# A change to a kernel

A Trainium2 kernel in raw Bass. Each change is traced through the code before it is run; then its result is given, and at the end why.

## The inputs

From the reference program:

~~~python
D_MODEL = 2048
BATCH = 1
SEQ = 256
DEPTH = 2
CHUNK = 64
N_MIXERS = 2
N_ATTN_LAYERS = (DEPTH + 1) // 2
N_SGU_LAYERS = DEPTH // 2
HEAD_DIM = 64
N_HEADS = D_MODEL // HEAD_DIM
N_KV_HEADS = 4
GROUP = N_HEADS // N_KV_HEADS
Q_WIDTH = N_HEADS * HEAD_DIM
KV_WIDTH = N_KV_HEADS * HEAD_DIM
QKV_WIDTH = Q_WIDTH + 2 * KV_WIDTH
WINDOW = 128
WINDOW_CHUNKS = WINDOW // CHUNK
BAND = WINDOW_CHUNKS * CHUNK
ROT_DIM = HEAD_DIM // 4
ROPE_THETA = 500000.0
NEG_INF = -1e30
SGU_BLOCK = 128
SGU_WIDTH = D_MODEL
SGU_GROUPS = 8
SGU_GROUP_DIM = SGU_WIDTH // SGU_GROUPS
D_FF = 4 * D_MODEL
NORM_EPS = 1e-6
POS_OFFSET_MAX = 65536
kernel_name = "hybrid_swa_sink_gmlp_trunk"
_drawn_inputs = setup_inputs
def setup_inputs(seed: int = 0) -> dict:
    key = jax.random.key(seed)
    ks = jax.random.split(key, 16)
    f32 = jnp.float32
    x = jax.random.normal(ks[0], (BATCH, SEQ, D_MODEL), f32)
    offsets = jax.random.randint(ks[1], (BATCH, 1), 0, POS_OFFSET_MAX, dtype=jnp.int32)
    positions = offsets + jnp.arange(SEQ, dtype=jnp.int32)[None, :]
    norm_gains = 1.0 + 0.05 * jax.random.normal(ks[2], (DEPTH, 4, D_MODEL), f32)
    attn_w_qkv = jax.random.normal(ks[3], (N_ATTN_LAYERS, D_MODEL, QKV_WIDTH), f32) * D_MODEL ** -0.5
    attn_w_o = jax.random.normal(ks[4], (N_ATTN_LAYERS, Q_WIDTH, D_MODEL), f32) * Q_WIDTH ** -0.5
    attn_sinks = jax.random.normal(ks[5], (N_ATTN_LAYERS, N_HEADS), f32)
    sgu_w_in = jax.random.normal(ks[6], (N_SGU_LAYERS, D_MODEL, 2 * SGU_WIDTH), f32) * D_MODEL ** -0.5
    sgu_ln_g = 1.0 + 0.05 * jax.random.normal(ks[7], (N_SGU_LAYERS, SGU_WIDTH), f32)
    sgu_ln_b = 0.02 * jax.random.normal(ks[8], (N_SGU_LAYERS, SGU_WIDTH), f32)
    sgu_w_s = jax.random.normal(ks[9], (N_SGU_LAYERS, SGU_GROUPS, SGU_BLOCK, SGU_BLOCK), f32) * SGU_BLOCK ** -0.5
    sgu_b_s = 0.1 * jax.random.normal(ks[10], (N_SGU_LAYERS, SGU_GROUPS, SGU_BLOCK), f32)
    sgu_w_out = jax.random.normal(ks[11], (N_SGU_LAYERS, SGU_WIDTH, D_MODEL), f32) * SGU_WIDTH ** -0.5
    mlp_w_up = jax.random.normal(ks[12], (DEPTH, D_MODEL, D_FF), f32) * D_MODEL ** -0.5
    mlp_w_down = jax.random.normal(ks[13], (DEPTH, D_FF, D_MODEL), f32) * D_FF ** -0.5
    return {"x": x, "positions": positions, "norm_gains": norm_gains,
            "attn_w_qkv": attn_w_qkv, "attn_w_o": attn_w_o, "attn_sinks": attn_sinks,
            "sgu_w_in": sgu_w_in, "sgu_ln_g": sgu_ln_g, "sgu_ln_b": sgu_ln_b,
            "sgu_w_s": sgu_w_s, "sgu_b_s": sgu_b_s, "sgu_w_out": sgu_w_out,
            "mlp_w_up": mlp_w_up, "mlp_w_down": mlp_w_down}
def setup_inputs(seed=0):
    import zlib
    import numpy as np
    out = dict(_drawn_inputs(seed))
    spreads = {}
    factors = {'attn_sinks': 6.809, 'sgu_ln_b': 5.769}
    for name, (base, spread) in spreads.items():
        noise = np.random.default_rng([zlib.crc32(name.encode()), seed]).standard_normal(out[name].shape)
        drawn = base * np.exp(spread * noise) if base else spread * noise
        out[name] = __import__('jax').numpy.asarray(drawn.astype(out[name].dtype))
    for name, factor in factors.items():
        out[name] = (out[name] * factor).astype(out[name].dtype)
    return out
~~~

## The kernel

This version passes the check below. Parts that the changes do not touch are left out, as marked.

~~~python
import math
from contextlib import ExitStack, contextmanager
import numpy as np
import concourse.bass as bass
from concourse import mybir
F32 = mybir.dt.float32
F32R = mybir.dt.float32r
I32 = mybir.dt.int32
ALU = mybir.AluOpType
ACT = mybir.ActivationFunctionType
AX_X = mybir.AxisListType.X
P = 128
SEQ = 256
TOK = SEQ // P
D = 2048
KB = D // P
COL = 512
NB = D // COL
SLAB_KB = 2
# ... lines 20 to 23 left out
PAIRS = KB // SLAB_KB // 2
QUARTERS = 4
HEADS, HD, KVH = 32, 64, 4
# ... lines 27 to 38 left out
X_PARTS = [(0,), (1,)] + [(2 * i, 2 * i + 1) for i in range(1, KB // SLAB_KB)]
# ... lines 40 to 58 left out
        self.eng, self.sem, self.n = eng, sem, 0
# ... lines 60 to 65 left out
        before = self.n
# ... lines 67 to 70 left out
def trunk(nc, x, x_cols, pos_cols, gains, gain_cols_in, w_qkv, w_o, sinks, w_in, ln_g, ln_b, w_s_turned, b_s_cols, w_out,
          w_up, w_down, out):
    ctx = ExitStack()
    with ctx:
        def sb(name, shape, dt=F32):
            return ctx.enter_context(nc.sbuf_tensor(name, shape, dt))
        def bank(name):
            return ctx.enter_context(nc.psum_tensor(name, [P, COL], F32))
        def sem(name):
            return ctx.enter_context(nc.semaphore(name))
        h = sb("h", [P, TOK, D])
        y = sb("y", [P, TOK, D])
        a_hi = sb("a_hi", [P, KB, SEQ], F32R)
        a_lo = sb("a_lo", [P, KB, SEQ], F32R)
        b_hi = sb("b_hi", [P, KB, SEQ], F32R)
        b_lo = sb("b_lo", [P, KB, SEQ], F32R)
        w_raw = sb("w_raw", [P, RAW_SLOTS, SLAB])
        w_hi = sb("w_hi", [P, SLOTS, SLAB], F32R)
        w_lo = sb("w_lo", [P, SLOTS, SLAB], F32R)
        gain = sb("gain", [P, D])
        s = sb("s", [P, TOK, COL])
        work = sb("work", [P, 3072])
# ... lines 93 to 98 stand in the diff
        sum_sq = sb("sum_sq", [P, TOK])
        mean_sq = sb("mean_sq", [P, TOK])
        root = sb("root", [P, TOK])
        r_in = sb("r_in", [P, TOK])
# ... lines 103 to 123 left out
        xT = yf[:, :].rearrange("p (k n) -> p k n", k=KB)
# ... lines 125 to 128 left out
        probs = [buf[:, 0:1024].rearrange("p (b n) -> p b n", b=2) for buf in (work, gain)]
# ... lines 130 to 132 left out
        s_first = y[:, :, 0:COL]
        sT = work[:, 0:4 * SEQ].rearrange("p (k n) -> p k n", k=4)
        lnb = work[:, 0:D]
        wsT = work[:, D:D + SG * P].rearrange("p (g n) -> p g n", g=SG)
        acc = [bank("acc0"), bank("acc1")]
        tb = [bank("t0"), bank("t1")]
        scores = ctx.enter_context(nc.psum_tensor("scores", [P, 2, COL], F32))
# ... lines 140 to 146 stand in the diff
        part_landed = sem("part_landed")
        x_hi = sem("x_hi")
        x_lo = sem("x_lo")
        part_hi = sem("part_hi")
# ... lines 151 to 155 left out
        row_landed = [sem(f"row_landed{i}") for i in range(6)]
# ... lines 157 to 163 left out
        half_done = sem("half_done")
        acc_free = sem("acc_free")
# ... lines 166 to 168 left out
        h_ready = sem("h_ready")
        squared = sem("squared")
        s_turned = sem("s_turned")
        b_hi_made = sem("b_hi_made")
# ... lines 173 to 178 stand in the diff
        norm_done = sem("norm_done")
        angles_made = sem("angles_made")
        sincos_made = sem("sincos_made")
        qkv_evac = sem("qkv_evac")
# ... lines 183 to 199 left out
        ws_masked = sem("ws_masked")
# ... lines 201 to 207 left out
        def at_least(eng, sem_, value):
            if not isinstance(value, int) or value > 0:
                eng.wait_ge(sem_, value)
        def product_done(eng, blk, t):
            if t == 0:
                eng.wait_ge(half_done, blk + 1)
            else:
                eng.wait_ge(slab_used, (blk + 1) * (2 * PAIRS))
# ... lines 216 to 227 left out
        def _(sp):
            def load_x(n):
                kb = slice(X_PARTS[n][0], X_PARTS[n][-1] + 1)
                sp.dma_start(xT[:, kb, :], x_cols[:, kb, :]).then_inc(x_landed[n], 16)
# ... lines 232 to 263 left out
            with sp.Fori(1, NB) as j:
                load_block(j + B_Q, w_qkv[0], j * COL)
            with sp.Fori(0, NB) as j:
                load_block(j + B_WO, w_o[0], j * COL)
            load_mlp(B_MLP0, 0)
            with sp.Fori(0, NB) as j:
                load_block(j + B_V, w_in[0], j * COL + D)
            with sp.Fori(0, NB) as j:
                load_block(j + B_U, w_in[0], j * COL)
            with sp.Fori(0, NB) as j:
                load_block(j + B_OUT, w_out[0], j * COL)
            load_mlp(B_MLP1, 1)
            for n in range(UNITS):
                t, c = n // NB, n % NB
                f = slice(c * COL, (c + 1) * COL)
# ... lines 279 to 282 left out
        def _(pool):
            nc.gpsimd.memset(ident[:, :], 0.0).then_inc(consts_made, 1)
            pool.wait_ge(consts_made, 1)
            nc.gpsimd.affine_select(out=ident[:, :], in_=ident[:, :], compare_op=ALU.not_equal, fill=1.0,
                                    base=0, pattern=[[-1, P]], channel_multiplier=1).then_inc(consts_made, 1)
            for i in range(HALF):
                f = float(np.float32(THETA) ** np.float32(-2.0 * i / ROT))
# ... lines 290 to 316 stand in the diff
                    pe.wait_ge(lo_made, blk * (2 * PAIRS) + (i + 1))
                for k in parts:
                    kb = i * SLAB_KB + k
# ... lines 320 to 338 stand in the diff
                at_least(pe, t_lo, (use0 + n - 1) * 4)
                for k in range(4):
# ... lines 341 to 355 stand in the diff
                zeros = b_hi[:, 0:2, :].rearrange("p k n -> p (k n)")
                for _ in range(count):
                    nc.tensor.matmul(ob[1][:, :], lhsT=zeros[:, 0:P], rhs=zeros, start=True, stop=True)
            def kv_block():
                w1, w2 = w_hi[:, 0, 0:COL], w_lo[:, 0, 0:COL]
                tok = [slice(t * P, (t + 1) * P) for t in range(TOK)]
                pe.wait_ge(x_hi, 1)
                pe.wait_ge(part_hi, 1)
                for t in range(TOK):
                    nc.tensor.matmul(sc[t], lhsT=a_hi[:, 0, tok[t]], rhs=w1, start=True, stop=False)
                pe.wait_ge(x_lo, 1)
                for t in range(TOK):
                    nc.tensor.matmul(sc[t], lhsT=a_lo[:, 0, tok[t]], rhs=w1, start=False, stop=False)
                pe.wait_ge(part_lo, 1)
                for t in range(TOK):
                    nc.tensor.matmul(sc[t], lhsT=a_hi[:, 0, tok[t]], rhs=w2, start=False, stop=False)
                for i in range(2 * PAIRS):
                    pe.wait_ge(x_lo, (i + 1) * SLAB_KB)
                    for t in range(TOK):
                        multiply_slab(B_KV, a_hi, a_lo, i, t, sc, parts=range(0 if i else 1, SLAB_KB))
            def first_block(blk, use0):
                order = [(t, i) for t in range(TOK) for i in range(6)] + [(t, i) for t in range(TOK) for i in (6, 7)]
                units = {0: 2, 2: 3, 4: 4, 6: 5, 8: 6, 10: 7}
                for step, (t, i) in enumerate(order):
                    pe.wait_ge(t_lo, (use0 + UNIT.index((i // 2, t))) * 4 + (i % 2 + 1) * SLAB_KB)
                    multiply_slab(blk, a_hi, a_lo, i, t)
                    if step in units:
# ... lines 383 to 392 stand in the diff
                for pair in range(PAIRS):
                    pe.wait_ge(b_ready, index(pair + 1))
                    for half in range(TOK):
                        multiply(blk, b_hi, b_lo, pair, half)
# ... lines 397 to 402 left out
            def score(g, half):
# ... lines 404 to 409 left out
                for i in range(2):
                    c = 2 * half + i
                    nk, k0 = keys(c)
                    for a in range(2):
                        for e in range(2):
                            row = slice(e * HD, (e + 1) * HD)
                            last = nc.tensor.matmul(scores[:, e, (2 * i + a) * P:(2 * i + a) * P + nk],
                                                    lhsT=qT[row, c, 2 * a:2 * a + 2, :].rearrange("p h n -> p (h n)"),
                                                    rhs=k_cur[row, k0:k0 + nk], start=True, stop=True)
# ... lines 419 to 446 left out
            def attend(blk, g, x_hi, x_lo, in_o=False):
# ... lines 448 to 454 left out
                between = {}
                if in_o:
# ... lines 457 to 459 left out
                    between[3, 0] = lambda: weigh_v(g, 1)
                    steps[3, 0] = [lambda: pe.wait_ge(o_lo, 2 * KVH)]
                plain_block(blk, x_hi, x_lo, steps, between, back=1)
            def mlp(base, layer, use0, then):
                def quarter(q, blk, first, then=None, last=False):
                    if isinstance(q, int):
                        if first:
                            first_block(blk, use0)
                        else:
                            plain_block(blk, a_hi, a_lo)
                        for j in range(1, NB):
                            plain_block(blk + j, a_hi, a_lo, j=j)
                    else:
                        with pe.Fori(0, NB // 2) as j:
# ... lines 474 to 483 stand in the diff
                quarter(QUARTERS - 1, base + (QUARTERS - 1) * 2 * NB, False, then, True)
            pe.wait_ge(zeros_made, 1)
            idle_products(10)
# ... lines 487 to 494 left out
            plain_block(B_Q, a_hi, a_lo, {(1, 1): [lambda: transpose_k(0)], (2, 0): [lambda: transpose_k(1)]})
            pe.wait_ge(kt_copied, 2)
            with pe.Fori(0, KVH - 1) as g:
                attend(g + (B_Q + 1), g, a_hi, a_lo)
            pe.wait_ge(o_lo, 2 * (KVH - 1))
            attend(B_WO, KVH - 1, b_hi, b_lo, in_o=True)
            for j in range(1, NB - 1):
                plain_block(j + B_WO, b_hi, b_lo, j=j)
            last_block(B_WO + NB - 1, 0)
            mlp(B_MLP0, 0, 0, T_V)
            first_block(B_V, T_V)
            for j in range(1, NB):
                plain_block(j + B_V, a_hi, a_lo, j=j)
# ... lines 508 to 516 left out
            def first_gates():
                pe.wait_ge(ws_landed, 32)
                pe.wait_ge(ws_masked, 1)
# ... lines 520 to 531 left out
        def _(act):
            def split_slab(blk, i):
# ... lines 534 to 536 left out
                nc.scalar.activation(w_hi[:, i % SLOTS, :], w_raw[:, i % RAW_SLOTS, :], ACT.Copy).then_inc(hi_made, 1)
# ... lines 538 to 544 left out
            def split_ahead(blk, pair):
                split_next(blk, 2 * pair, 2 * pair + 1)
            def split_unit(n, use0, norm):
                pair, t = UNIT[n]
                act.wait_ge(t_filled, use0 + n + 1)
                for k in range(4):
                    kb = 4 * pair + k
# ... lines 552 to 554 left out
            def turned_to_b(n, j):
                act.wait_ge(s_turned, n + 1)
                nc.scalar.activation(b_hi[:, bass.ds(j * 4, 4), :], sT, ACT.Copy).then_inc(b_hi_made, 1)
            def take_root(tok=slice(0, TOK)):
                norms[0] += 1
                act.wait_ge(norm_mean, norms[0])
                nc.scalar.activation(root[:, tok], mean_sq[:, tok], ACT.Sqrt).then_inc(norm_root, 1)
            def last_root(t, n):
                norms[0] += 1
                act.wait_ge(norm_mean, norms[0])
                act.wait_ge(y_squared, n + 2 * (NB - 1) + t + 1)
                nc.scalar.activation(root[:, t:t + 1], ssq[:, t, NB - 1:NB], ACT.Sqrt, scale=1.0 / D,
                                     bias=mean_sq[:, t:t + 1]).then_inc(norm_root, 1)
            norms = [0]
            def square_h(t, part):
                f = slice(part * D // 2, (part + 1) * D // 2)
                nc.scalar.activation(b_hi[:, 8 * part + 4 * t:8 * part + 4 * t + 4, :].rearrange("p k n -> p (k n)"),
                                     h[:, t, f], ACT.Square, accum_out=pre_ssq[:, part, t:t + 1]).then_inc(norm_sum, 1)
            def kv_block(evac):
                def gained(kb):
                    nc.scalar.activation(a_hi[:, kb, :], xT[:, kb, :], ACT.Copy, scale=gain_cols[:, kb:kb + 1]
                                         ).then_inc(x_hi, 1)
# ... lines 577 to 583 left out
                nc.scalar.activation(w_hi[:, 0, 0:COL], w_raw[:, 0, 0:COL], ACT.Copy).then_inc(part_hi, 1)
# ... lines 585 to 587 left out
                nc.scalar.activation(w_hi[:, 0, COL:SLAB], w_raw[:, 0, COL:SLAB], ACT.Copy).then_inc(hi_made, 1)
# ... lines 589 to 604 left out
                act.wait_ge(norm_done, norms[0])
                evac(0)
                evac(1)
            def first_block(blk, use0, norm, evac):
# ... lines 609 to 613 left out
                split_unit(2, use0, norm)
                split_ahead(blk - 1, 3)
                split_unit(3, use0, norm)
                split_unit(4, use0, norm)
                split_next(blk, 0)
                square(0, 0)
                split_unit(5, use0, norm)
                split_next(blk, 1)
                square(1, 0)
                split_unit(6, use0, norm)
                split_next(blk, 2)
                square(0, 1)
                split_unit(7, use0, norm)
# ... lines 627 to 629 left out
                act.wait_ge(norm_done, norms[0])
                evac(0)
                split_ahead(blk, 2)
                evac(1)
                split_ahead(blk, 3)
            h_seen = [0]
            def read_out(blk, t, dst, func, j=0):
# ... lines 637 to 646 stand in the diff
                    split_ahead(base + j, pair)
                if n is not None:
                    for t in range(TOK):
                        square_y(base + j, j, t, n)
# ... lines 651 to 663 stand in the diff
                    act.wait_ge(acc_free, blk * 2 + (t + 1))
                    nc.scalar.activation(dst[:, t, :], dst[:, t, :], ACT.Square).then_inc(squared, 1)
                def up_evac(blk, j):
                    for t in range(TOK):
# ... lines 668 to 670 left out
                def quarter(q, blk, first, last):
                    if first:
                        first_block(blk, use0, 4 * layer + 2, lambda t: up_tile(blk, t, 0, s_first))
                        for pair in range(PAIRS):
# ... lines 675 to 677 left out
                    else:
                        for pair in range(PAIRS):
                            split_ahead(blk, pair)
                        up_evac(blk, 0)
                    for j in range(2 if first else 1, NB):
# ... lines 683 to 711 left out
            def kv_evac(t):
# ... lines 713 to 717 left out
                nc.scalar.activation(v_band[:, 2 * t, :], sc[t][:, 256:512], ACT.Copy, scale=r_in[:, t:t + 1]
                                     ).then_inc(acc_free, 1)
# ... lines 720 to 723 left out
            def q_evac(blk, t):
                read_out(blk, t, s[:, t, :], ACT.Copy).then_inc(acc_free, 1)
# ... lines 726 to 742 left out
            def exponentials(g, half):
                act.wait_ge(max_made, g * 2 + (half + 1))
                for i in range(2):
                    nk, _ = keys(2 * half + i)
                    for m in range(PAIRED):
                        e, a = m // 2, m % 2
                        nc.scalar.activation(probs[half][:, i, m * P:m * P + nk],
                                             scores[:, e, (2 * i + a) * P:(2 * i + a) * P + nk], ACT.Exp,
                                             bias=neg_max[:, i, m:m + 1], scale=SCALE,
                                             accum_out=p_sum[:, i, m:m + 1])
# ... lines 753 to 802 left out
            def v_tile(j, t):
                read_out(j + B_V, t, y[:, t, j * COL:(j + 1) * COL], ACT.Gelu_apprx_tanh, j).then_inc(acc_free, 1)
# ... lines 805 to 812 left out
            def u_evac(j):
                for t in range(TOK):
                    read_out(j + B_U, t, s[:, t, :], ACT.Gelu_apprx_tanh, j).then_inc(acc_free, 1)
            split_ahead(B_U, 0)
            take_root()
            for pair in range(1, PAIRS):
# ... lines 819 to 832 left out
            for t in range(TOK):
                square_y(B_OUT, 0, t, 4 * NB)
            nc.scalar.activation(warm[:, :], ident[:, 0:1], ACT.Sqrt)
            with act.Fori(1, NB - 1) as j:
                product_to_y(B_OUT, j, 4 * NB)
            last_block(B_OUT + NB - 1, 4 * NB, (T_MLP1 - UNITS, 6))
            mlp(B_MLP1, 1, T_MLP1 - UNITS, 6 * NB, None)
        @block.vector
# ... lines 841 to 847 stand in the diff
                                        w_hi[:, i % SLOTS, :].bitcast(F32), ALU.subtract).then_inc(lo_made, 1)
            def split_slabs(blk, pair):
                for i in (2 * pair, 2 * pair + 1):
                    split_slab(blk, i)
            def split_next(blk, *slabs):
                for i in slabs:
                    if not (isinstance(blk, int) and blk == BLOCKS - 1 and i + 2 * LEAD >= 2 * PAIRS):
                        split_slab(*slab_ahead(blk, i))
            def split_ahead(blk, pair):
                split_next(blk, 2 * pair, 2 * pair + 1)
            def split_unit(n, use0, norm):
                pair, t = UNIT[n]
                dve.wait_ge(t_hi, use0 + n + 1)
                for k in range(4):
                    kb = 4 * pair + k
                    tok = slice(t * P, (t + 1) * P)
                    nc.vector.scalar_tensor_tensor(
                        out=a_lo[:, kb, tok], in0=tb[n % 2][:, k * P:(k + 1) * P],
                        scalar=gain_cols[:, norm * KB + kb:norm * KB + kb + 1],
                        in1=a_hi[:, kb, tok].bitcast(F32), op0=ALU.mult, op1=ALU.subtract).then_inc(t_lo, 1)
# ... lines 868 to 874 left out
            def turn(blk, values=s):
                dve.wait_ge(lo_made, blk * (2 * PAIRS) + 4)
# ... lines 877 to 881 left out
            def low_of_b(n, j):
                dve.wait_ge(b_hi_made, n + 1)
                at = (slice(None), bass.ds(j * 4, 4))
                nc.vector.tensor_tensor(b_lo[at], sT, b_hi[at].bitcast(F32), ALU.subtract).then_inc(b_ready, 1)
            def turn_to_b(n, j, blk):
                turn(blk)
                low_of_b(n, j)
            def update_h(n, done=h_ready):
# ... lines 890 to 895 stand in the diff
            def mean(tok=slice(0, TOK)):
                norms[0] += 1
                nc.vector.tensor_scalar(mean_sq[:, tok], sum_sq[:, tok], 1.0 / D, EPS, ALU.mult, ALU.add
                                        ).then_inc(norm_mean, 1)
            def inverse(dst, tok=slice(0, TOK)):
                dve.wait_ge(norm_root, norms[0])
                nc.vector.reciprocal(dst[:, tok], root[:, tok]).then_inc(norm_done, 1)
            def kv_block():
                def low_of_x(kb):
                    dve.wait_ge(x_hi, kb + 1)
                    nc.vector.scalar_tensor_tensor(
                        out=a_lo[:, kb, :], in0=xT[:, kb, :], scalar=gain_cols[:, kb:kb + 1],
                        in1=a_hi[:, kb, :].bitcast(F32), op0=ALU.mult, op1=ALU.subtract).then_inc(x_lo, 1)
                low_of_x(0)
                dve.wait_ge(part_hi, 1)
                nc.vector.tensor_tensor(w_lo[:, 0, 0:COL], w_raw[:, 0, 0:COL], w_hi[:, 0, 0:COL].bitcast(F32),
# ... lines 912 to 914 left out
                nc.vector.tensor_tensor(w_lo[:, 0, COL:SLAB], w_raw[:, 0, COL:SLAB], w_hi[:, 0, COL:SLAB].bitcast(F32),
                                        ALU.subtract).then_inc(lo_made, 1)
                for i in range(1, 2 * PAIRS):
                    for kb in X_PARTS[i + 1]:
                        low_of_x(kb)
# ... lines 920 to 924 left out
                dve.wait_ge(norm_sum, sums[0])
# ... lines 926 to 929 left out
            def first_block(blk, use0, norm):
# ... lines 931 to 935 left out
                split_unit(4, use0, norm)
                update_h(6)
                split_next(blk, 0)
                split_unit(5, use0, norm)
                split_next(blk, 1)
                update_h(7)
                split_unit(6, use0, norm)
                split_next(blk, 2)
                split_unit(7, use0, norm)
                sums[0] += 2 * TOK
                dve.wait_ge(norm_sum, sums[0])
                link(nc.vector.tensor_tensor(sum_sq[:, :], pre_ssq[:, 0, :], pre_ssq[:, 1, :], ALU.add))
# ... lines 948 to 952 left out
            def tile_to_y(blk, j, add, t):
                dst = y[:, t, bass.ds(j * COL, COL)]
                product_done(dve, blk, t)
                dve.wait_ge(acc_free, blk * 2 + t)
                if add:
                    nc.vector.tensor_tensor(dst, sums_of[j % 2][t][:, :], dst, ALU.add).then_inc(acc_free, 1)
                else:
                    nc.vector.tensor_copy(dst, sums_of[j % 2][t][:, :]).then_inc(acc_free, 1)
# ... lines 961 to 974 stand in the diff
                to_y(blk0 + j, j, add)
                if n is not None:
                    for t in range(TOK):
                        scale_y(j, t, n)
            def finish_y(blk0, add, n, then=None):
# ... lines 980 to 985 stand in the diff
                link(nc.vector.tensor_reduce(sum_sq[:, :], ssq[:, :, 0:NB - 1], AX_X, ALU.add))
                nc.vector.tensor_scalar(mean_sq[:, :], sum_sq[:, :], 1.0 / D, EPS, ALU.mult, ALU.add
                                        ).then_inc(norm_mean, 2)
                for t in range(TOK):
# ... lines 990 to 1010 stand in the diff
                    turn_to_b(b_index(layer, q, j), j, blk)
                def quarter(q, blk, first, last):
                    if first:
                        first_block(blk, use0, 4 * layer + 2)
# ... lines 1015 to 1020 left out
                    else:
                        for pair in range(PAIRS):
                            split_ahead(blk, pair)
                    with dve.Fori(2 if first else 1, NB) as j:
# ... lines 1025 to 1029 left out
                    split_ahead(blk + NB, 3)
                    to_y(blk + NB, 0, not first)
                    if last:
                        for t in range(TOK):
# ... lines 1034 to 1041 stand in the diff
                dve.wait_ge(row_landed[1 if layer == 0 else 5], 16)
                quarter(QUARTERS - 1, base + (QUARTERS - 1) * 2 * NB, False, True)
            def rotary_angles():
                dve.wait_ge(pos_landed, 16)
                link(nc.vector.tensor_copy(pos_f[:, :], pos_i[:, :]))
                dve.wait_ge(consts_made, 2 + HALF)
                for t in range(TOK):
                    last = nc.vector.tensor_scalar(ang[:, t, :], freq[:, :], pos_f[:, t:t + 1], None, ALU.mult)
                link(last)
                for i in range(2):
                    last = nc.vector.tensor_scalar(turns[:, i], ang[:, :, :], 1.0 / TWO_PI, 0.25 * i, ALU.mult, ALU.add)
                link(last)
                link(nc.vector.tensor_scalar(turns[:, :, :, :], turns[:, :, :, :], ROUNDER, None, ALU.add))
                link(nc.vector.tensor_scalar(turns[:, :, :, :], turns[:, :, :, :], ROUNDER, None, ALU.subtract))
                for n, part in enumerate((PI_1, PI_2, PI_3)):
                    for i in range(2):
                        last = nc.vector.scalar_tensor_tensor(
                            out=red[:, i], in0=turns[:, i], scalar=-part, in1=ang[:, :, :] if n == 0 else red[:, i],
                            op0=ALU.mult, op1=ALU.add)
                    link(last)
                link(nc.vector.tensor_scalar(red[:, 1], red[:, 1], math.pi / 2, None, ALU.add))
                nc.vector.tensor_scalar(red[:, :, :, :], red[:, :, :, :], PI_MAX, -PI_MAX, ALU.min, ALU.max
                                        ).then_inc(angles_made, 1)
            nc.vector.memset(b_hi[:, 0:2, :].bitcast(F32), 0.0).then_inc(zeros_made, 1)
            kv_block()
            def rotate(x, tiles, heads):
# ... lines 1068 to 1076 left out
                nc.vector.tensor_tensor(t2, part[2], part[3], ALU.add).then_inc(rotated, 1)
# ... lines 1078 to 1082 left out
            dve.wait_ge(acc_free, 2 * B_KV + 2)
# ... lines 1084 to 1088 left out
            def rotate_q(blk, t):
                dve.wait_ge(acc_free, blk * 2 + (t + 1))
# ... lines 1091 to 1188 left out
            dve.wait_ge(row_landed[0], 16)
# ... lines 1190 to 1194 left out
            def v_stats(j):
                for t in range(TOK):
                    dve.wait_ge(acc_free, j * 2 + (2 * B_V + t + 1))
                    nc.vector.bn_stats(stats[:, t, bass.ds(j, 1), :].rearrange("p a n -> p (a n)"),
                                       y[:, t, bass.ds(j * COL, COL)]).then_inc(dve_chain, 1)
# ... lines 1200 to 1213 left out
            nc.vector.tensor_scalar(mean_sq[:, :], moments[:, :, 1], EPS, None, ALU.add).then_inc(norm_mean, 1)
            split_ahead(B_U, 0)
            inverse(r_out)
            dve.wait_ge(norm_done, norms[0])
            dve.wait_ge(row_landed[2], 16)
            dve.wait_ge(row_landed[3], 16)
            dve.wait_ge(bs_landed, 16)
            def layer_norm(c):
# ... lines 1222 to 1226 left out
                for t in range(TOK):
                    nc.vector.scalar_tensor_tensor(out=y[:, t, f], in0=y[:, t, f], scalar=r_out[:, t:t + 1],
                                                   in1=lnb[:, f], op0=ALU.mult, op1=ALU.add).then_inc(normed, 1)
# ... lines 1230 to 1237 left out
            def apply_gates(j):
                for t in range(TOK):
                    dve.wait_ge(acc_free, j * 2 + (2 * B_U + t + 1))
# ... lines 1241 to 1261 left out
            dve.wait_ge(row_landed[4], 16)
# ... lines 1263 to 1298 left out
~~~

## The check

Each version is built for the chip and then run in the instruction-level simulator with its race detector on. The run must end, and the outputs must be finite and agree with the reference within bounds. A version can fail by a data race, a semaphore race, a deadlock, NaN or inf, wrong values, a read of memory that it has not written, or a refusal by the build. The simulator fills memory that was never written with NaN and refuses most reads of bytes that still belong to an earlier tile.

## Change 1, to the kernel above

~~~diff
--- before.py
+++ after.py
@@ -93,6 +93,7 @@
         ident = sb("ident", [P, P])
         gain_cols = sb("gain_cols", [P, 8 * KB])
         warm = sb("warm", [P, 1])
+        passed = sb("passed", [P, 1])
         bs_cols = sb("bs_cols", [P, SG])
         ssq = sb("ssq", [P, TOK, NB])
         pre_ssq = sb("pre_ssq", [P, 2, TOK])
@@ -140,7 +141,8 @@
         sc = [scores[:, 0, :], scores[:, 1, :]]
         ob = [bank("o0"), bank("o1")]
         sums_of = [acc, sc]
-        junk = ob[1]
+        junk = a_hi[:, KB - 2:KB, :].rearrange("p k n -> p (k n)")
+        last_sum = ob
         x_landed = [sem(f"x_landed{i}") for i in range(len(X_PARTS))]
         h_landed = [sem(f"h_landed{i}") for i in range(len(H_PARTS))]
         gains_landed = sem("gains_landed")
@@ -173,6 +175,8 @@
         b_ready = sem("b_ready")
         y_squared = sem("y_squared")
         y_scaled = sem("y_scaled")
+        last_read = sem("last_read")
+        last_scaled = sem("last_scaled")
         norm_sum = sem("norm_sum")
         norm_mean = sem("norm_mean")
         norm_root = sem("norm_root")
@@ -290,27 +294,43 @@
                 nc.gpsimd.memset(freq[:, i:i + 1], f).then_inc(consts_made, 1)
             def load_row(n, dst, row):
                 pool.dma_start(dst, row.partition_broadcast(P)).then_inc(row_landed[n], 16)
+            def scale_last(finish, row):
+                pool.wait_ge(row_landed[row], 16)
+                if finish == 1:
+                    pool.wait_ge(ws_masked, 1)
+                for t in range(TOK):
+                    pool.wait_ge(last_read, finish * TOK + t + 1)
+                    at_least(pool, last_scaled, finish * TOK + t)
+                    nc.gpsimd.tensor_tensor(s[:, t, :], s[:, t, :], gain[:, D - COL:D], ALU.mult
+                                            ).then_inc(last_scaled, 1)
             pool.wait_ge(pt_filled, KVH + 1)
             load_row(0, gain[:, :], gains[0, 1])
             pool.dma_start(bs_cols[:, :], b_s_cols).then_inc(bs_landed, 16)
-            pool.wait_ge(y_scaled, 2 * NB)
+            scale_last(0, 0)
+            pool.wait_ge(y_scaled, 2 * (NB - 1))
+            pool.wait_ge(last_scaled, TOK)
             load_row(1, gain[:, :], gains[0, 3])
             nc.gpsimd.memset(wsT[CHUNK:P, :, 0:CHUNK], 0.0).then_inc(ws_masked, 1)
             pool.dma_start(wsT[0:CHUNK, :, :], w_s_turned[0:CHUNK]).then_inc(ws_landed, 16)
             pool.dma_start(wsT[CHUNK:P, :, CHUNK:P], w_s_turned[CHUNK:P, :, CHUNK:P]).then_inc(ws_landed, 16)
             pool.wait_ge(b_ready, up_index(0, QUARTERS, 0))
             load_row(3, lnb, ln_b[0])
-            pool.wait_ge(y_scaled, 4 * NB)
+            scale_last(1, 1)
+            pool.wait_ge(y_scaled, 4 * (NB - 1))
+            pool.wait_ge(last_scaled, 2 * TOK)
             pool.wait_ge(h_ready, 2 * UNITS)
             pool.wait_ge(half_done, B_V + 1)
             load_row(2, gain[:, :], ln_g[0])
             pool.wait_ge(normed, 2 * NB)
             load_row(4, gain[:, :], gains[1, 1])
-            pool.wait_ge(y_scaled, 6 * NB)
+            scale_last(2, 4)
+            pool.wait_ge(y_scaled, 6 * (NB - 1))
+            pool.wait_ge(last_scaled, 3 * TOK)
             load_row(5, gain[:, :], gains[1, 3])
+            scale_last(3, 5)
         @block.tensor
         def _(pe):
-            def multiply_slab(blk, act_hi, act_lo, i, t, bank=acc, back=2, parts=range(SLAB_KB)):
+            def multiply_slab(blk, act_hi, act_lo, i, t, bank=acc, back=2, parts=range(SLAB_KB), more=False, held=False):
                 if i == 0 and not (isinstance(blk, int) and blk <= B_Q):
                     pe.wait_ge(acc_free, blk * 2 + (t + 1 - 2 * back))
                 if t == 0 and parts[-1] == SLAB_KB - 1:
@@ -320,19 +340,20 @@
                     tok = slice(t * P, (t + 1) * P)
                     col = slice(k * COL, (k + 1) * COL)
                     w1, w2 = w_hi[:, i % SLOTS, col], w_lo[:, i % SLOTS, col]
-                    nc.tensor.matmul(bank[t][:, :], lhsT=act_hi[:, kb, tok], rhs=w1, start=(kb == 0), stop=False)
+                    nc.tensor.matmul(bank[t][:, :], lhsT=act_hi[:, kb, tok], rhs=w1, start=(kb == 0 and not more),
+                                     stop=False)
                     nc.tensor.matmul(bank[t][:, :], lhsT=act_hi[:, kb, tok], rhs=w2, start=False, stop=False)
                     last = nc.tensor.matmul(bank[t][:, :], lhsT=act_lo[:, kb, tok], rhs=w1,
-                                            start=False, stop=(kb == KB - 1))
+                                            start=False, stop=(kb == KB - 1 and not held))
                 if t == 1:
                     last.then_inc(slab_used, 1)
                 elif i == 2 * PAIRS - 1:
                     last.then_inc(half_done, 1)
-            def multiply(blk, x_hi, x_lo, pair, t, between=None, j=0, back=2):
-                multiply_slab(blk, x_hi, x_lo, 2 * pair, t, sums_of[j % 2], back)
+            def multiply(blk, x_hi, x_lo, pair, t, between=None, j=0, back=2, bank=None, more=False, held=False):
+                multiply_slab(blk, x_hi, x_lo, 2 * pair, t, bank or sums_of[j % 2], back, more=more, held=held)
                 if between:
                     between()
-                multiply_slab(blk, x_hi, x_lo, 2 * pair + 1, t, sums_of[j % 2], back)
+                multiply_slab(blk, x_hi, x_lo, 2 * pair + 1, t, bank or sums_of[j % 2], back, more=more, held=held)
             def transpose_unit(n, use0):
                 pair, t = UNIT[n]
                 pe.wait_ge(h_ready, h_base[0] + n + 1)
@@ -341,15 +362,15 @@
                     f = (4 * pair + k) * P
                     last = nc.tensor.transpose(tb[n % 2][:, k * P:(k + 1) * P], h[:, t, f:f + P], ident[:, :])
                 last.then_inc(t_filled, 1)
-            def last_block(blk, use0=None):
+            def last_block(blk, use0=None, more=False):
                 for pair in (0, 1):
                     for t in range(TOK):
-                        multiply(blk, b_hi, b_lo, pair, t, j=NB - 1)
+                        multiply(blk, b_hi, b_lo, pair, t, bank=last_sum, more=more)
                 for t in range(TOK):
                     for i in range(4, 8):
                         if t == 1 and i == 7 and use0 is not None:
                             transpose_unit(0, use0)
-                        multiply_slab(blk, b_hi, b_lo, i, t, sums_of[(NB - 1) % 2])
+                        multiply_slab(blk, b_hi, b_lo, i, t, last_sum, more=more)
                 if use0 is not None:
                     transpose_unit(1, use0)
             def idle_products(count):
@@ -383,10 +404,10 @@
                         transpose_unit(units[step], use0)
                 h_base[0] += UNITS
             h_base = [0]
-            def plain_block(blk, x_hi, x_lo, hooks=None, between=None, j=0, back=2):
+            def plain_block(blk, x_hi, x_lo, hooks=None, between=None, j=0, back=2, bank=None, more=False, held=False):
                 for pair in range(PAIRS):
                     for half in range(TOK):
-                        multiply(blk, x_hi, x_lo, pair, half, (between or {}).get((pair, half)), j, back)
+                        multiply(blk, x_hi, x_lo, pair, half, (between or {}).get((pair, half)), j, back, bank, more, held)
                         for step in (hooks or {}).get((pair, half), ()):
                             step()
             def first_down(blk, index):
@@ -474,10 +495,12 @@
                             for odd in range(2):
                                 plain_block(j * 2 + (blk + odd), a_hi, a_lo, j=odd)
                     first_down(blk + NB, lambda j: b_index(layer, q, j))
-                    for j in range(1, NB - 1 if last else NB):
+                    for j in range(1, NB - 1):
                         plain_block(blk + (NB + j), b_hi, b_lo, j=j)
                     if last:
-                        last_block(blk + 2 * NB - 1, then)
+                        last_block(blk + 2 * NB - 1, then, more=True)
+                    else:
+                        plain_block(blk + (2 * NB - 1), b_hi, b_lo, bank=last_sum, more=not first, held=True)
                 quarter(0, base, True)
                 with pe.Fori(1, QUARTERS - 1) as q:
                     quarter(q, q * (2 * NB) + base, False)
@@ -637,10 +660,17 @@
                 product_done(act, blk, t)
                 act.wait_ge(acc_free, blk * 2 + t)
                 return nc.scalar.activation(dst, sums_of[j % 2][t][:, :], func, scale=r_in[:, t:t + 1])
+            def square_last(blk, t, n):
+                product_done(act, blk, t)
+                act.wait_ge(y_squared, n + 2 * (NB - 1) + t)
+                nc.scalar.activation(junk, last_sum[t][:, :], ACT.Square, accum_out=ssq[:, t, NB - 1:NB]
+                                     ).then_inc(y_squared, 1)
+            def read_last(t):
+                nc.scalar.activation(s[:, t, :], last_sum[t][:, :], ACT.Copy).then_inc(last_read, 1)
             def square_y(blk, j, t, n):
                 act.wait_ge(acc_free, blk * 2 + (t + 1))
                 at_least(act, y_squared, j * TOK + (n + t))
-                nc.scalar.activation(junk[:, :], y[:, t, bass.ds(j * COL, COL)], ACT.Square,
+                nc.scalar.activation(junk, y[:, t, bass.ds(j * COL, COL)], ACT.Square,
                                      accum_out=ssq[:, t, bass.ds(j, 1)]).then_inc(y_squared, 1)
             def product_to_y(base, j, n=None):
                 for pair in range(PAIRS):
@@ -651,13 +681,15 @@
             def last_block(blk, n, then=None):
                 for pair in range(PAIRS - 1):
                     split_ahead(blk, pair)
-                square_y(blk, NB - 1, 0, n)
+                square_last(blk, 0, n)
                 last_root(0, n)
+                read_last(0)
                 if then:
                     split_unit(0, *then)
                     split_unit(1, *then)
-                square_y(blk, NB - 1, 1, n)
+                square_last(blk, 1, n)
                 last_root(1, n)
+                read_last(1)
             def mlp(base, layer, use0, n, then):
                 def up_tile(blk, t, j, dst=s):
                     read_out(blk, t, dst[:, t, :], ACT.Relu, j).then_inc(acc_free, 1)
@@ -841,7 +873,7 @@
         def _(dve):
             chain = Chain(dve, dve_chain)
             link = chain.link
-            norms, sums, squares, seen_h = [0], [0], [0], [0]
+            norms, sums, squares, seen_h, finishes = [0], [0], [0], [0], [0]
             def split_slab(blk, i):
                 dve.wait_ge(hi_made, blk * (2 * PAIRS) + (i + 1))
                 nc.vector.tensor_tensor(w_lo[:, i % SLOTS, :], w_raw[:, i % RAW_SLOTS, :],
@@ -890,6 +922,8 @@
                 pair, t = UNIT[n]
                 f = slice(pair * COL, (pair + 1) * COL)
                 last = pair == NB - 1
+                if last:
+                    dve.wait_ge(last_scaled, finishes[0] + t + 1)
                 nc.vector.scalar_tensor_tensor(out=h[:, t, f], in0=s[:, t, :] if last else y[:, t, f],
                                                scalar=r_out[:, t:t + 1],
                                                in1=h[:, t, f], op0=ALU.mult, op1=ALU.add).then_inc(done, 1)
@@ -961,14 +995,14 @@
             def to_y(blk, j, add):
                 for t in range(TOK):
                     tile_to_y(blk, j, add, t)
+            def pass_by(blk, t):
+                product_done(dve, blk, t)
+                dve.wait_ge(acc_free, blk * 2 + t)
+                nc.vector.memset(passed[:, :], 0.0).then_inc(acc_free, 1)
             def scale_y(j, t, n):
                 dst = y[:, t, bass.ds(j * COL, COL)]
                 dve.wait_ge(y_squared, j * TOK + (n + t + 1))
                 nc.vector.tensor_tensor(dst, dst, gain[:, bass.ds(j * COL, COL)], ALU.mult).then_inc(y_scaled, 1)
-            def scale_to_s(blk, t):
-                dve.wait_ge(acc_free, 2 * blk + t + 1)
-                nc.vector.tensor_tensor(s[:, t, :], y[:, t, D - COL:D], gain[:, D - COL:D], ALU.mult
-                                        ).then_inc(y_scaled, 1)
             def product_to_y(blk0, j, add, n=None):
                 for pair in range(PAIRS):
                     split_ahead(blk0 + j, pair)
@@ -980,6 +1014,7 @@
                 for j in range(1, NB - 1):
                     product_to_y(blk0, j, add, n)
                 blk = blk0 + NB - 1
+                finishes[0] = n // NB
                 for pair in range(PAIRS - 1):
                     split_ahead(blk, pair)
                 dve.wait_ge(y_squared, n + 2 * (NB - 1))
@@ -990,21 +1025,16 @@
                     tok = slice(t, t + 1)
                     if t == 1 and then:
                         split_unit(0, *then)
-                    tile_to_y(blk, NB - 1, add, t)
-                    if not (t == 1 and then):
-                        scale_to_s(blk, t)
-                    else:
                         split_unit(1, *then)
                     norms[0] += 1
-                    if t == 1 and then:
-                        scale_to_s(blk, t)
                     inverse(r_out, tok)
                     dve.wait_ge(norm_done, norms[0])
-                    dve.wait_ge(y_scaled, n + 2 * (NB - 1) + t + 1)
+                    dve.wait_ge(y_scaled, n // NB * (NB - 1) + 2 * (NB - 1))
                     for unit in range(3 * t, 3 * t + (3 if t == 0 or not then else 1)):
                         update_h(unit, h_ready if then else out_ready)
                     if not then:
                         update_h(UNIT.index((NB - 1, t)), out_ready)
+                    pass_by(blk, t)
             def mlp(base, layer, use0, n, then):
                 def s_to_b(q, j, blk):
                     dve.wait_ge(squared, up_index(layer, q, j + 1) * TOK)
@@ -1034,8 +1064,12 @@
                             scale_y(0, t, n)
                         finish_y(blk + NB, True, n, then)
                     else:
-                        for j in range(1, NB):
+                        for j in range(1, NB - 1):
                             product_to_y(blk + NB, j, not first)
+                        for pair in range(PAIRS):
+                            split_ahead(blk + 2 * NB - 1, pair)
+                        for t in range(TOK):
+                            pass_by(blk + 2 * NB - 1, t)
                 quarter(0, base, True, False)
                 with dve.Fori(1, QUARTERS - 1) as q:
                     quarter(q, q * (2 * NB) + base, False, False)
~~~

### Trace

1. The diff, in order.
   - SBUF gains `passed` [P,1]. `junk` moves from PSUM `ob[1]` to `a_hi[:, 14:16, :]` (512 columns). `last_sum = ob`.
   - New semaphores: `last_read`, `last_scaled`.
   - Pool: `scale_last` multiplies `s` by `gain[:, 1536:2048]`; the `y_scaled` thresholds become 6, 12, 18, each with a `last_scaled` wait.
   - PE: `more`, `held` and `bank` arguments. Down block j=3 goes to `ob`, held across MLP quarters.
   - ACT: `square_last` and `read_last` (ob to `s`).
   - DVE: `scale_to_s` and the j=3 `tile_to_y` go. `pass_by`, a `last_scaled` wait in `update_h` and a new `y_scaled` formula arrive.

2. `junk` in `a_hi`: can a square overwrite operands still being read? `square_y` runs for B_WO, for the last MLP quarter's down blocks and for B_OUT. All of these multiply `b_hi`/`b_lo`. It waits `acc_free >= blk*2+t+1`, which DVE raises after `product_done`, and the Trainium skill's TensorE page says matmuls complete in program order. So the Q, up and U products that read `a_hi` are over. DVE's reads of `a_hi` in `split_unit` fed the up and U products through `t_lo`, and those in `kv_block` fed the Q products through `x_lo`, so they are over too.

3. Can a square hit freshly split units? In `last_block`, ACT runs units 0 and 1 between the two `square_last` calls. The order list and `UNIT.index((i // 2, t))` pair units 0 to 2 with t=0, pairs 0 to 2; 3 to 5 with t=1; 6 and 7 with pair 3. Units 0 and 1 write kb 0 to 7, whereas junk is kb 14 and 15. Units 6 and 7 come after `update_h(6)` and `update_h(7)`, behind `r_out`, `norm_root` and the last `y_squared`. Successive junk writes are chained: `square_last` waits `n+6+t`, following n+0 to n+5. An F32R SBUF output is legal for ACT, and the sum goes to fp32 `ssq`.

4. Is `ob` free at its first use in W_O? `steps[3, 0]` holds PE for `o_lo >= 2*KVH` before the end of block B_WO, and `o_lo` is the low half of the attention output. How it is formed from `ob` is left out, but that count covers every group. The old `square_y` already overwrote `ob[1]` after this point. The gate lines are left out; the B_OUT operands in `b` come after them.

5. MLP accumulation. Quarter 0: `more=False`, so kb 0 has start=True; `held=True`, so kb 15 has stop=False. Quarters 1 and 2: `more=True`, start never set. Quarter 3: `last_block(..., more=True)`, stop at kb 15. The skill's PSUM page says a start clears bits only in its own bank and quadrants. The intervening starts target `acc`, `sc` and `tb`, all separate banks. `idle_products` writes `ob[1]` before the first block, and its zeros lie in `b_hi`. The sum over four quarters is therefore complete, replacing the SBUF additions in `y`.

6. Bank reuse through `acc_free`. A block at i=0 waits `blk*2+t+1-4`, so block blk-2 is released. After j=3 (ob) the next block, j=0, uses `acc`; its blk-2 is the j=2 block that used `acc`. The following j=1 uses `sc`; its blk-2 is the ob block, whose release `pass_by` comes after j=1's earlier release of `sc`. `pass_by` waits `product_done` and `acc_free >= blk*2+t`, then adds one, so each block still adds two in order. Consecutive writes of `passed` are chained by that same wait. `passed` is never read, so no unwritten byte is exposed.

7. Is `ob` rewritten before ACT has read it? `read_last(t)` raises `last_read`; Pool raises `last_scaled`; `update_h(6)` and `update_h(7)` wait for it and raise `h_ready`; PE transposes wait for that before the next stage's products can finish. `square_last` is complete earlier, since `last_root` waits on its `y_squared`. The next ob write comes after all of these.

8. Writers of `s`. ACT's `read_last(0)` overwrites `s[:, 0, :]`: were the prior DVE readers done? They made `b` through `turn` and `low_of_b`, and `square_last` waited on a product that needs all of `b_ready`. Pool reads after `last_read >= finish*2+t+1` and writes in place. DVE reads after `last_scaled >= finishes+t+1`. With n = 0, 8, 16, 24, `finishes = n // NB` is 0, 2, 4, 6, which matches two Pool increments per finish. The next ACT write of `s` needs an up block, hence `h_ready`.

9. Gains. `scale_last` pairs (0,0), (1,1), (2,4), (3,5) select `gains[0,1]`, `gains[0,3]`, `gains[1,1]`, `gains[1,3]`, each after its `row_landed`. Each reload of `gain` waits `y_scaled` 6, 12 or 18, which are DVE's reads (three columns by two tiles per finish), and `last_scaled` 2, 4 or 6, Pool's own. DVE's wait `n//NB*3+6` gives 6, 12, 18, 24: reachable, and full. GpSimd touches only SBUF here, as the skill requires.

10. Does the finish deadlock? DVE t=0 needs `norm_root`, from `last_root(0)`, which needs `norm_mean` (already raised by 2) and `square_last(0)`, which needs `half_done`. DVE then updates units 0 to 2 and passes t=0. PE transposes unit 0 before its final slab; ACT and DVE split 0 and 1; PE finishes; `square_last(1)` follows, then root 1, then unit 3, then `pass_by` t=1. The t=0 `pass_by` needs only `half_done`. Pool depends on ACT and an earlier row load. In the final finish, `update_h` for (3,0) waits 7, raised from `read_last(0)`, which needs nothing later from DVE. No cycle.

11. Removed waits: `scale_to_s` waited `acc_free` for `y`; columns 1536 to 2047 of `y` are no longer an operand of `update_h`. Values match: raw product times gain times `r_out` plus `h`, with `ssq[:, t, 3]` taken from the same PSUM sum.

12. No printed line yields a fault. The riskiest new access is the PSUM sum in `ob` kept open over four quarters and then read by ACT. It is closed by `stop=(kb == KB - 1 and not held)`, by `product_done(act, blk, t)` before the read, and by the `last_read`, `last_scaled`, `h_ready` chain before reuse. Remaining doubt lies in omitted lines that may touch `ob` or `junk`. The forecast is a pass.

Verdict before the run: it passes the check (chance of passing: 85 in 100).

### Result

The version passed the check. It also gave the right result on a Trainium2 chip.

## Why change 1 passed

A near version failed with a data race:

~~~text
PsumBankConflict: PSUM bank conflict (core 0): Activation READ(o0) and the earlier DVE READ(o0) both use PSUM bank 6, partitions 0-31, and nothing orders them: the earlier instruction is DVE instruction #325 and engine Activation is only synchronized with DVE instructions through #318.
Prior Instruction I-12135 : DVE TensorTensor wait:S[half_done]>=9 out=[dt.float32@s_set:[[1024, 128], [1, 512]]] in=[dt.float32@o0_set:[[512, 128], [1, 512]], dt.float32@gain_set+1536:[[2048, 128], [1, 512]]] op=AluOpType.mult  update:S[y_scaled]++1
[cut]
~~~

From that version to this one (the hunks that bear on the fault; 8 others are left out):

~~~diff
--- before.py
+++ after.py
@@ -293,8 +295,19 @@
             def load_row(n, dst, row):
                 pool.dma_start(dst, row.partition_broadcast(P)).then_inc(row_landed[n], 16)
+            def scale_last(finish, row):
+                pool.wait_ge(row_landed[row], 16)
+                if finish == 1:
+                    pool.wait_ge(ws_masked, 1)
+                for t in range(TOK):
+                    pool.wait_ge(last_read, finish * TOK + t + 1)
+                    at_least(pool, last_scaled, finish * TOK + t)
+                    nc.gpsimd.tensor_tensor(s[:, t, :], s[:, t, :], gain[:, D - COL:D], ALU.mult
+                                            ).then_inc(last_scaled, 1)
             pool.wait_ge(pt_filled, KVH + 1)
             load_row(0, gain[:, :], gains[0, 1])
             pool.dma_start(bs_cols[:, :], b_s_cols).then_inc(bs_landed, 16)
-            pool.wait_ge(y_scaled, 2 * NB)
+            scale_last(0, 0)
+            pool.wait_ge(y_scaled, 2 * (NB - 1))
+            pool.wait_ge(last_scaled, TOK)
             load_row(1, gain[:, :], gains[0, 3])
             nc.gpsimd.memset(wsT[CHUNK:P, :, 0:CHUNK], 0.0).then_inc(ws_masked, 1)
@@ -648,4 +666,6 @@
                 nc.scalar.activation(junk, last_sum[t][:, :], ACT.Square, accum_out=ssq[:, t, NB - 1:NB]
                                      ).then_inc(y_squared, 1)
+            def read_last(t):
+                nc.scalar.activation(s[:, t, :], last_sum[t][:, :], ACT.Copy).then_inc(last_read, 1)
             def square_y(blk, j, t, n):
                 act.wait_ge(acc_free, blk * 2 + (t + 1))
@@ -664,4 +684,5 @@
                 square_last(blk, 0, n)
                 last_root(0, n)
+                read_last(0)
                 if then:
                     split_unit(0, *then)
@@ -669,4 +690,5 @@
                 square_last(blk, 1, n)
                 last_root(1, n)
+                read_last(1)
             def mlp(base, layer, use0, n, then):
                 def up_tile(blk, t, j, dst=s):
@@ -901,4 +923,6 @@
                 f = slice(pair * COL, (pair + 1) * COL)
                 last = pair == NB - 1
+                if last:
+                    dve.wait_ge(last_scaled, finishes[0] + t + 1)
                 nc.vector.scalar_tensor_tensor(out=h[:, t, f], in0=s[:, t, :] if last else y[:, t, f],
                                                scalar=r_out[:, t:t + 1],
@@ -980,8 +1004,4 @@
                 dve.wait_ge(y_squared, j * TOK + (n + t + 1))
                 nc.vector.tensor_tensor(dst, dst, gain[:, bass.ds(j * COL, COL)], ALU.mult).then_inc(y_scaled, 1)
-            def scale_to_s(blk, t):
-                product_done(dve, blk, t)
-                nc.vector.tensor_tensor(s[:, t, :], last_sum[t][:, :], gain[:, D - COL:D], ALU.mult
-                                        ).then_inc(y_scaled, 1)
             def product_to_y(blk0, j, add, n=None):
                 for pair in range(PAIRS):
@@ -1006,9 +1027,8 @@
                         split_unit(0, *then)
                         split_unit(1, *then)
-                    scale_to_s(blk, t)
                     norms[0] += 1
                     inverse(r_out, tok)
                     dve.wait_ge(norm_done, norms[0])
-                    dve.wait_ge(y_scaled, n + 2 * (NB - 1) + t + 1)
+                    dve.wait_ge(y_scaled, n // NB * (NB - 1) + 2 * (NB - 1))
                     for unit in range(3 * t, 3 * t + (3 if t == 0 or not then else 1)):
                         update_h(unit, h_ready if then else out_ready)
~~~

The easiest place to break is bank `ob` at a finish, now that block j=3 stays in PSUM. In the near version two engines read it. ACT ran `square_last` on `last_sum[t]`, while DVE ran `scale_to_s`, which waited only `product_done` and multiplied `last_sum[t]` by `gain`. The message names that pair on `o0`, bank 6, partitions 0-31: DVE TensorTensor with `half_done>=9`, and Activation synchronized with DVE only through #318. Both waited for the matmul; nothing ordered them with each other.

The rule is in the message and agrees with the Trainium skill's PSUM page: two engines on one bank and quadrant collide, reads against reads included.

This version removes the DVE reader. `scale_to_s` and its call are gone, and ACT alone reads the bank: `square_last`, then `read_last`, which copies it to `s`. Pool applies the gain in SBUF, where it is allowed, after `pool.wait_ge(last_read, finish * TOK + t + 1)`. DVE reads `s` after `dve.wait_ge(last_scaled, finishes[0] + t + 1)`. `pass_by` writes only `passed`, so it raises `acc_free` without touching PSUM. The later PE write is held back by the chain `last_read`, `last_scaled`, `h_ready`.

The trace in hindsight. The forecast was right, but no step asked whether two engines read `ob` together, the near version's fault. Step 7 came nearest, with the reuse chain.
False:
- Step 8, "a product that needs all of `b_ready`": at finish 0 the printed waits of the W_O blocks for their operands are on `o_lo`, not `b_ready`.
- Step 8, "needs an up block": after finish 1 the next printed ACT write of `s` is `u_evac`.
- Step 9, "Each reload of `gain` waits `y_scaled`": row 4 waits `normed`, 8.
- Step 10, "needs only `half_done`": `pass_by` also waits `acc_free`.
- Step 10, "split 0 and 1; PE finishes": PE transposes unit 1 after its final slab, so unit 1 is split only after that.
- Step 11, "no longer an operand of `update_h`": `scale_to_s` read those columns; `update_h` already took `s`.

Steps 4 and 8 rested on left-out lines. The passing runs settle the doubt about omitted users of `ob` and `junk`.

To carry over. When a result is left in PSUM instead of SBUF, list every engine that reads its bank and check that reads on different engines are ordered with each other, not just with the matmul.
